# State-space and attention mixer, memory attention, and product-key expert layer

A Trainium2 kernel in Tile, and a series of changes to it. Each change is traced through the code, then its result is given.

`front` normalises the tokens, runs a state-space scan, interleaves attention heads with its gated unit and the memory projections in the sequence given by `PLAN`, and then applies memory attention. `peer` finds expert indices and gates, evaluates all experts densely for token blocks 1 to 3, and gathers expert rows for block 0. Nearly every weight matrix passes through `load_split`, which forms an F32R pair `hi` and `lo` so that `mm3`, or `v_phase` itself, can build each product from three matmuls. Tiles share slots by tag: `wraw`, `whi` and `wlo` for weights, "g", "s" and "a" for the eight PSUM banks, `t2`, `t4`, `act`, `b8` and `p8` for data. The scheduler orders engines by tracked reads and writes, and a tile's slot is released after all its accessors.

## The inputs

The reference program's inputs, by name, type and shape:

~~~text
x: float32 [1, 512, 1024]
mem: float32 [1, 256, 1024]
norm_mix_g: float32 [1, 1024]
w_in: float32 [1, 1024, 2048]
att_q_g: float32 [1, 64]
att_k_g: float32 [1, 64]
rel_bias: float32 [1, 8, 192]
ssm_lam_re: float32 [1, 32, 64]
ssm_lam_im: float32 [1, 32, 64]
ssm_log_step: float32 [1, 32]
ssm_b_re: float32 [1, 32, 64, 16]
ssm_b_im: float32 [1, 32, 64, 16]
ssm_c_re: float32 [1, 32, 16, 64]
ssm_c_im: float32 [1, 32, 16, 64]
ssm_d: float32 [1, 32, 16]
ssm_w_glu: float32 [1, 512, 512]
ssm_b_glu: float32 [1, 512]
att_out_g: float32 [1, 512]
ssm_out_g: float32 [1, 512]
w_out: float32 [1, 1024, 1024]
norm_mem_g: float32 [1, 1024]
norm_memkv_g: float32 [1, 1024]
w_mem_q: float32 [1, 1024, 1024]
w_mem_k: float32 [1, 1024, 1024]
w_mem_v: float32 [1, 1024, 1024]
mem_q_g: float32 [1, 256]
mem_k_g: float32 [1, 256]
w_mem_o: float32 [1, 1024, 1024]
norm_peer_g: float32 [1, 1024]
w_peer_q: float32 [1, 1024, 2048]
peer_keys: float32 [1, 8, 2, 128, 128]
peer_u: float32 [1, 16384, 1024]
peer_v: float32 [1, 16384, 1024]
~~~

## The kernel

This version passes the check below. Parts that the changes do not touch are left out, as marked.

~~~python
from contextlib import ExitStack
import numpy as np
import concourse.bass as bass
import concourse.tile as tile
from concourse import mybir
from concourse.masks import make_identity
F32 = mybir.dt.float32
F32R = mybir.dt.float32r
BF16 = mybir.dt.bfloat16
FP16 = mybir.dt.float16
I32 = mybir.dt.int32
U32 = mybir.dt.uint32
AF = mybir.ActivationFunctionType
OP = mybir.AluOpType
AX = mybir.AxisListType
PSUM = bass.MemoryType.PSUM
DRAM = bass.MemoryType.DRAM
EPS = 1e-6
NEG = -1e30
NEG_BIG = -3.0e38
TWO_PI = 6.283185307179586
C1 = 6.28125
C2 = 0.0019350051879882812
C3 = TWO_PI - C1 - C2
MAGIC = 12582912.0
VEC = {}
_o = 0
for _n, _w in (("gatt", 4), ("gssm", 4), ("bglu", 4), ("gmq", 2), ("gmk", 2), ("gaq", 1), ("gak", 1),
               ("lstep", 16), ("lre", 16), ("lim", 16)):
    VEC[_n] = (_o, _w)
    _o += _w
NVEC = _o
NB8 = 10
PLAN = 'im012kK34g5v6V7'
POG = 0
LK = "g"
LV = "gv"
LO = "gv"
LM = "g"
LG = "v"
LQ = "g"
NSB = 3
NPT = 3
QT = 'ggaaagga'
NT_ = "s"
OT = "ss"
BANKS = {"g": 2, "s": 2, "a": 4}
class Ctx:
    pass
def setup(tc, es):
# ... lines 51 to 54 left out
    pool = lambda n, **k: es.enter_context(tc.tile_pool(name=n, **k))
    c.cp, c.ps, c.wp, c.tp, c.dr = (pool("cp", bufs=1), pool("ps", bufs=1, space=PSUM), pool("wp", bufs=1),
                                    pool("tmp", bufs=2), pool("dr", bufs=1, space=DRAM))
    V, S, G, P = c.V, c.S, c.G, c.P
    c.ident = c.cp.tile([128, 128], F32, name="ident")
    make_identity(nc, c.ident)
    c.eps = c.cp.tile([128, 1], F32, name="eps")
    G.memset(c.eps, EPS)
    c.ones = c.cp.tile([128, 2], F32, name="ones")
    G.memset(c.ones, 1.0)
    c.mhalf = c.cp.tile([128, 4], F32, name="mhalf")
    G.memset(c.mhalf, -0.5)
    c.X0 = c.cp.tile([128, 1024], F32, name="X0")
    c.h2 = c.dr.tile([4, 128, 1024], F32, name="h2")
    def pst(tag, name):
        return c.ps.tile([128, 512], F32, tag="ps" + tag, name=name, bufs=BANKS[tag])
    def t2(name, w=512, dt=F32):
        return c.tp.tile([128, w], dt, tag="t2", name=name, bufs=6)
    def t4(name, dt=F32, w=1024):
        return c.tp.tile([128, w], dt, tag="t4", name=name, bufs=4)
    def small(name, shape, dt=F32, bufs=4):
        return c.tp.tile(shape, dt, tag=name, name=name, bufs=bufs)
    def p8(shape, name, dt):
        return c.cp.tile(shape, dt, tag="p8", name=name, bufs=4)
    def vc(name, i=None):
        o, w = VEC[name]
        return c.vec[:, o:o + w] if i is None else c.vec[:, o + i:o + i + 1]
    def load_split(src, leng=None):
        if isinstance(leng, str):
            c.alt += 1
            leng = None if leng[c.alt % len(leng)] == "v" else G
        sh = list(src.shape)
        raw = c.wp.tile(sh, F32, tag="wraw", name="wraw", bufs=3)
        nc.sync.dma_start(raw, src)
        hi = c.wp.tile(sh, F32R, tag="whi", name="whi", bufs=4)
        lo = c.wp.tile(sh, F32R, tag="wlo", name="wlo", bufs=4)
        S.activation(hi, raw, AF.Copy)
        leng = leng or V
        ins = leng.tensor_tensor(lo, raw, hi, op=OP.subtract).ins
        if leng is G:
            c.lo_ins = ins
        c.split_ins = ins
        return hi, lo
    def rpow(dst, src, scale):
        n = src.shape[1]
        v = small("rv", [128, 4])
        V.tensor_scalar(v[:, :n], src, scale, EPS, op0=OP.mult, op1=OP.add)
        G.tensor_tensor(dst, v[:, :n], c.mhalf[:, :n], op=OP.pow)
    def mm3(out, lhs, rhs, first, last):
        P.matmul(out, lhs[0], rhs[0], start=first, stop=False)
        P.matmul(out, lhs[0], rhs[1], start=False, stop=False)
        P.matmul(out, lhs[1], rhs[0], start=False, stop=last)
    def gemmT(out, src, XT, leng=None):
        w = load_split(src, leng)
        for k in range(8):
            mm3(out, [t[:, k] for t in w], [t(k) for t in XT], k == 0, k == 7)
    def gemmT2(outs, srcs, XT, halves, leng=None):
        ws = [load_split(s, leng) for s in srcs]
        for h in halves:
            t_ = slice(h * 256, h * 256 + 256)
            for out, w in zip(outs, ws):
                for k in range(8):
                    mm3(out[:, t_], [t[:, k] for t in w], [t(k)[:, t_] for t in XT], k == 0, k == 7)
    def gemmN(srcs, XT, blocks, evac, k0=0, leng=None):
        ws = [[load_split(s, leng or G) for s in col] for col in srcs]
        for b in blocks:
            for ct, col in enumerate(ws):
                pv = pst("g", "pv")
                nk = 2 * len(col)
                for k in range(nk):
                    mm3(pv, [t(k0 + k)[:, b * 128:(b + 1) * 128] for t in XT], [t[:, k % 2] for t in col[k // 2]],
                        k == 0, k == nk - 1)
                evac(b, ct, pv)
    def gemmK(srcs, XT, blocks, evac, tag="g", leng=None):
        pvs = [pst(tag, "pv") for _ in blocks]
        for i, s in enumerate(srcs):
            w = load_split(s, leng or G)
            for b, pv in zip(blocks, pvs):
                for k in range(2):
                    mm3(pv, [t(2 * i + k)[:, b * 128:(b + 1) * 128] for t in XT], [t[:, k] for t in w],
                        i == 0 and k == 0, i == len(srcs) - 1 and k == 1)
        for b, pv in zip(blocks, pvs):
            evac(b, 0, pv)
    def norm_T(src, blocks, gain, hl, keep=None, gb=None):
        if gb is None:
            gb = t4("gb")
            nc.sync.dma_start(gb, gain.partition_broadcast(128))
        for b in blocks:
            xn = t4("xn")
            ss = small("nss", [128, 2])
            S.activation(xn, src(b), AF.Square, accum_out=ss[:, 0:1])
            rpow(ss[:, 1:2], ss[:, 0:1], 1.0 / 1024)
            V.scalar_tensor_tensor(xn, src(b), ss[:, 1:2], gb, op0=OP.mult, op1=OP.mult)
            if keep:
                keep(b, xn)
            for half in range(2):
                pt = pst("s", "ntp")
                for q in range(4):
                    k = half * 4 + q
                    P.transpose(pt[:, q * 128:(q + 1) * 128], xn[:, k * 128:(k + 1) * 128], c.ident)
                pt3 = pt.rearrange("p (k t) -> p k t", k=4)
                hi, lo = hl[0].part(half, b), hl[1].part(half, b)
                S.activation(hi, pt3, AF.Copy)
                c.nt_ins = V.tensor_tensor(lo, pt3, hi, op=OP.subtract).ins
    for f in (pst, t2, t4, small, p8, vc, load_split, rpow, mm3, gemmT, gemmT2, gemmN, gemmK, norm_T):
        setattr(c, f.__name__, f)
    return c
class Rows:
    def __init__(self, make, name, w=512):
        self.make, self.name, self.w, self.n, self.tl = make, name, w, 2048 // w, {}
    def tile(self, i):
        if i not in self.tl:
            self.tl[i] = self.make([128, self.n, self.w], f"{self.name}{i}", F32R)
        return self.tl[i]
    def __call__(self, k):
        return self.tile(k // self.n)[:, k % self.n]
    def part(self, half, b):
        k = half * 4
        return self.tile(k // self.n)[:, k % self.n:k % self.n + 4, b * 128:(b + 1) * 128]
def pair(make, name, w=512):
    return Rows(make, name + "h", w), Rows(make, name + "l", w)
def front(tc, I, c):
    nc, V, S, G, P, cp, tp = c.nc, c.V, c.S, c.G, c.P, c.cp, c.tp
    pst, t2, t4, small, vc, rpow, mm3, gemmT, gemmN, norm_T = (
        c.pst, c.t2, c.t4, c.small, c.vc, c.rpow, c.mm3, c.gemmT, c.gemmN, c.norm_T)
    ident, ones, load_split = c.ident, c.ones, c.load_split
    with tc.tile_pool(name="f1", bufs=1) as f1:
        def b8(shape, name, dt=F32):
            return f1.tile(shape, dt, tag="b8", name=name, bufs=NB8)
        def fx(name, shape, dt=F32):
            return f1.tile(shape, dt, name=name)
        c.vec = fx("vec", [128, NVEC])
        xr = I["x"].rearrange("(b p) d -> b p d", p=128)
        def load_x(h, gb=None):
            for b in range(4):
                nc.sync.dma_start(h[b // 2][:, b % 2], xr[b])
                if b == 0 and gb is not None:
                    nc.sync.dma_start(gb, I["gmix"].partition_broadcast(128))
            return lambda b: h[b // 2][:, b % 2]
# ... lines 194 to 200 left out
        AR = tab[:, 7, 0:128].rearrange("p (a g j) -> p a g j", a=2, g=16)
        XT = pair(c.p8, "XT")
        norm_T(x, range(4), None, XT, gb=gb)
        Us = c.dr.tile([4, 512, 128], F32, name="Us")
# ... lines 205 to 227 left out
        T = G.tensor_tensor
        def cmul(T, or_, oi, ar, ai, br, bi, t0, t1):
            T(t0, ar, br, op=OP.mult)
            T(t1, ai, bi, op=OP.mult)
            T(or_, t0, t1, op=OP.subtract)
            T(t0, ar, bi, op=OP.mult)
            T(t1, ai, br, op=OP.mult)
            T(oi, t0, t1, op=OP.add)
# ... lines 236 to 284 left out
        BB = c.X0.rearrange("p (a g c) -> p a g c", a=2, g=16)
# ... lines 286 to 291 left out
        def diag(T, dst, x, y, op):
            for a in range(2):
                r = slice(64 * a, 64 * a + 64)
                G.memset(dst[r, :, 64 * (1 - a):64 * (1 - a) + 64], 0.0)
                T(dst[r, :, r].rearrange("p g (j c) -> p g j c", j=4), x[r], y[r], op=op)
        def w4(n, g=16):
            return t4(n)[:, :g * 64].rearrange("p (g j c) -> p g j c", g=g, j=4)
# ... lines 299 to 341 left out
        def make_Mn(hf):
            s_ = slice(hf * 8, hf * 8 + 8)
            T = V.tensor_tensor if hf == 0 else G.tensor_tensor
# ... lines 345 to 393 left out
        XX = []
        def a2(name):
            return f1.tile([128, 512], F32, tag="asb", name=name, bufs=NSB)
        def p2(name):
            return f1.tile([128, 512], F32, tag="apt", name=name, bufs=NPT)
        def scan(q, MT):
            pb = [pst("s", "pb") for _ in range(2)]
            s_ = slice(q * 4, q * 4 + 4)
            v3 = lambda a: a.rearrange("p (g c) -> p g c", g=4)
            for h in range(2):
                for z in range(4):
                    P.matmul(pb[h][:, z * 128:(z + 1) * 128], MT[h][:, q % 2 * 4 + z], Ug[:, q * 4 + z], start=True, stop=True)
            X = t4("XX").rearrange("p (h g c) -> p h g c", h=2, g=4)
            XX.append(X)
            G.memset(X[:, :, :, 0:1], 0.0)
            br, bi = v3(pb[0]), v3(pb[1])
            tr, ti = Tr[:, s_], Ti[:, s_]
            x0, x1, zr_, zi_ = [v3(f(n_)) for n_, f in (("x0", p2), ("x1", p2), ("zr", a2), ("zi", a2))]
            V.tensor_tensor(x0, br, tr, op=OP.mult)
            V.tensor_tensor(x1, bi, ti, op=OP.mult)
            V.tensor_tensor(zr_, x0, x1, op=OP.add)
            V.tensor_tensor(x0, bi, tr, op=OP.mult)
            V.tensor_tensor(x1, br, ti, op=OP.mult)
            V.tensor_tensor(zi_, x0, x1, op=OP.subtract)
            for z in (zr_, zi_):
                for g in range(4):
                    V.tensor_tensor_scan(z[:, g], mag4[:, q * 4 + g:q * 4 + g + 1].broadcast_to([128, 128]), z[:, g], 0.0,
                                         op0=OP.mult, op1=OP.add)
            n_ = slice(0, 127)
            T = V.tensor_tensor
            T(x0, zr_, tr, op=OP.mult)
            T(x1, zi_, ti, op=OP.mult)
            T(X[:, 0, :, 1:128], x0[:, :, n_], x1[:, :, n_], op=OP.subtract)
            T(x0, zr_, ti, op=OP.mult)
            T(x1, zi_, tr, op=OP.mult)
            T(X[:, 1, :, 1:128], x0[:, :, n_], x1[:, :, n_], op=OP.add)
        def readout(q):
            py = pst("s", "py")
            for z in range(4):
                g = q * 4 + z
                X = XX[q]
                o = py[:, z * 128:(z + 1) * 128]
                P.matmul(o, Mx[:, g], Ug[:, g], start=True, stop=False)
                P.matmul(o, CAr[:, g], X[:, 0, z], start=False, stop=False)
                P.matmul(o, CAi[:, g], X[:, 1, z], start=False, stop=True)
            S.activation(Ug[:, q * 4:q * 4 + 4].rearrange("p g c -> p (g c)"), py, AF.Copy)
        yT = []
        def relay():
            Ys = c.dr.tile([32, 16, 4, 128], F32, name="Ys")
            for a in range(2):
                for j in range(4):
                    (nc.sync if j % 2 else nc.scalar).dma_start(
                        Ys.rearrange("(g a) ch j c -> a j ch g c", a=2)[a, j], Ug[64 * a + 16 * j:64 * a + 16 * j + 16])
            yT.append(b8([128, 4, 512], "yT"))
            nc.scalar.dma_start(yT[0], Ys.rearrange("(m g) ch j c -> (g ch) m (j c)", m=4))
        qk = [b8([128, 4, 512], n_) for n_ in ("qT", "kT")]
        gq8 = fx("gq8", [128, 1])
        V.tensor_scalar(gq8, vc("gaq", 0), 0.125, None, op0=OP.mult)
        ind = fx("ind", [128, 4, 8])
        nc.sync.dma_start(ind, I["ind"])
        sel, selr = t2("sel")[:8], f1.tile([8, 512], F32R, tag="bt", name="selr", bufs=2)
        nc.sync.dma_start(sel, I["sel"])
        V.tensor_copy(selr, sel)
        pns = []
        for i in range(2):
            pn = pst("a", "pn")
            for m in range(4):
                pq = pst("g", "pq")
                gemmT(pq, I["w_qk"][i * 4 + m], XT, G)
                sq = t2("sq")
                S.activation(sq, pq, AF.Square)
                S.activation(qk[i][:, m], pq, AF.Copy, scale=vc("gak", 0) if i else gq8)
                P.matmul(pn[:8], ind[:, m], sq, start=m == 0, stop=m == 3)
            pns.append(pn)
            if i == 0:
                local()
                MT = min_T(0, Mn)
                scan(0, MT)
            else:
                scan(1, MT)
                Mn = make_Mn(1)
                readout(0)
                readout(1)
                MT = min_T(1, Mn)
                scan(2, MT)
        rhl = []
        for pn in pns:
            vr, rs, nw = [t2(n_)[:8] for n_ in ("vr", "rs", "nw")]
            V.tensor_scalar(vr, pn[:8], 1.0 / 64, EPS, op0=OP.mult, op1=OP.add)
            S.activation(rs, vr, AF.Ln)
            S.activation(rs, rs, AF.Exp, scale=-0.5)
            V.tensor_tensor(nw, rs, rs, op=OP.mult)
            V.tensor_tensor(nw, nw, vr, op=OP.mult)
            V.tensor_scalar(nw, nw, -0.5, 1.5, op0=OP.mult, op1=OP.add)
            V.tensor_tensor(rs, rs, nw, op=OP.mult)
            rh, rl = t2("rh", 512, F32R)[:8], t2("rl", 512, F32R)[:8]
            V.tensor_copy(rh, rs)
            V.tensor_tensor(rl, rs, rh, op=OP.subtract)
            rhl.append((rh, rl))
        vN = b8([128, 4, 512], "vN")
        gemmN([[I["w_v"][i] for i in range(4)]], XT, range(4), lambda b, ct, p: S.activation(vN[:, b], p, AF.Copy), leng=V)
        scan(3, MT)
        readout(2)
        readout(3)
        relay()
        for i, (rh, rl) in enumerate(rhl):
            for m in range(4):
                pbc = pst("a", "pbc")
                P.matmul(pbc, selr[:, m * 128:(m + 1) * 128], rh, start=True, stop=False)
                P.matmul(pbc, selr[:, m * 128:(m + 1) * 128], rl, start=False, stop=True)
                V.tensor_tensor(qk[i][:, m], qk[i][:, m], pbc, op=OP.mult)
        M = []
        def mem_in():
            M.extend(pair(c.p8, "M", 256))
            me = c.p8([128, 2, 1024], "me", F32)
            nc.scalar.dma_start(me, I["mem"].rearrange("(b p) d -> p b d", p=128))
            norm_T(lambda b: me[:, b], range(2), I["gkv"], M)
        mkv = {}
        def mem_k(ct):
            if ct == 0:
                mkv["kN"] = b8([128, 2, 1024], "kN")
                mkv["ks"] = small("ks", [128, 2, 4], bufs=1)
            kN, ks = mkv["kN"], mkv["ks"]
            def ev(b, _, p):
                S.activation(kN[:, b, ct * 512:(ct + 1) * 512], p, AF.Copy)
                for e in range(2):
                    S.activation(t2("kj")[:, :256], p[:, e * 256:(e + 1) * 256], AF.Square,
                                 accum_out=ks[:, b, ct * 2 + e:ct * 2 + e + 1])
            c.gemmK([I["w_mk"][ct * 4 + i] for i in range(4)], M, range(2), ev, leng=LK)
            if ct == 0:
                return
            mkT = mkv["k"] = b8([128, 8, 256], "mkT")
            dg = []
            for b in range(2):
                rk = small("rk", [128, 4])
                rpow(rk, ks[:, b], 1.0 / 256)
                d_ = t2("dg").rearrange("p (h t) -> p h t", h=4)
                V.tensor_tensor(d_, ident.unsqueeze(1).broadcast_to([128, 4, 128]),
                                rk.unsqueeze(2).broadcast_to([128, 4, 128]), op=OP.mult)
                dg.append(d_)
            for hd in range(4):
                pk = pst("g", "pk")
                for m in range(2):
                    for b in range(2):
                        P.matmul(pk[:, m * 256 + b * 128:m * 256 + (b + 1) * 128], kN[:, b, hd * 256 + m * 128:hd * 256 + (m + 1) * 128],
                                 dg[b][:, hd], start=True, stop=True)
                for m in range(2):
                    S.activation(mkT[:, hd * 2 + m], pk[:, m * 256:(m + 1) * 256], AF.Copy, scale=vc("gmk", m))
        def mem_v(ct):
            if ct == 0:
                mkv["v"] = b8([128, 2, 1024], "mv")
            c.gemmK([I["w_mv"][ct * 4 + i] for i in range(4)], M, range(2),
                  lambda b, _, p: S.activation(mkv["v"][:, b, ct * 512:(ct + 1) * 512], p, AF.Copy), leng=LV)
        mix = pair(c.p8, "mix")
        rst = fx("rst", [128, 2, 4])
        def glu_in():
            yT.extend(b8([128, 4, 512], n, F32R) for n in ("yh", "yl"))
            S.activation(yT[0], yT[0], AF.Gelu)
            for m in range(4):
                S.activation(yT[1][:, m], yT[0][:, m], AF.Copy)
                V.tensor_tensor(yT[2][:, m], yT[0][:, m], yT[1][:, m], op=OP.subtract)
        def glu():
            yh, yl = yT[1:]
            sqs = t2("sqs")
# ... lines 558 to 579 left out
            rpow(rst[:, 1], pss[:, 0:8].rearrange("p (b t) -> p b t", t=2)[:, :, 0], 1.0 / 512)
        att = b8([128, 4, 512], "att")
        def att_head(h):
            qT, kT = qk
            r_ = slice((h % 2) * 64, (h % 2) * 64 + 64)
            bt = f1.tile([128, 512], F32, tag="bt", name="bt", bufs=2)
            nc.sync.dma_start(bt, I["bt"][h])
            G.memset(bt[0:64, 448:512], NEG)
            po = pst("g" if h < POG else "s", "po")
            sm = small("asm", [128, 2, 4])
            for grp in ((3,), (2,), (0, 1)):
                pS = pst("a", "pS")
                sb = a2("asb")
                pt = p2("apt")
                o = 0
                for b in grp:
                    n = 128 * (b + 1)
                    P.matmul(pS[:, o:o + n], qT[r_, h // 2, b * 128:(b + 1) * 128], kT[r_, h // 2, :n], start=True, stop=True)
                    V.tensor_tensor_reduce(sb[:, o:o + n], pS[:, o:o + n], bt[:, 512 - n:512], -1.0, -NEG_BIG, OP.add, OP.min, sm[:, 0, b:b + 1])
                    c.exp_ins = S.activation(sb[:, o:o + n], sb[:, o:o + n], AF.Exp, bias=sm[:, 0, b:b + 1], scale=-1.0, accum_out=sm[:, 1, b:b + 1]).ins
                    o += n
                for kb in range(o // 128):
                    P.transpose(pS[:, kb * 128:(kb + 1) * 128], sb[:, kb * 128:(kb + 1) * 128], ident)
                V.tensor_copy(pt[:, :o], pS[:, :o])
                o = 0
                for b in grp:
                    for kb in range(b + 1):
                        P.matmul(po[:, b * 64:(b + 1) * 64], pt[:, o:o + 128], vN[:, kb, h * 64:(h + 1) * 64],
                                 start=kb == 0, stop=kb == b)
                        o += 128
            V.reciprocal(sm[:, 1], sm[:, 1])
            V.tensor_tensor(att[:, :, h * 64:(h + 1) * 64], po[:, :256].rearrange("p (b d) -> p b d", b=4),
                            sm[:, 1].unsqueeze(2).broadcast_to([128, 4, 64]), op=OP.mult)
        todo = {"m": mem_in, "i": glu_in, "g": glu, "k": lambda: mem_k(0), "K": lambda: mem_k(1), "v": lambda: mem_v(0), "V": lambda: mem_v(1)}
        for o in PLAN:
            att_head(int(o)) if o.isdigit() else todo[o]()
        sums = small("sums", [128, 4])
        for b in range(4):
            junk = t2("aj")
            S.activation(junk, att[:, b], AF.Square, accum_out=sums[:, b:b + 1])
            pT = pst("s", "paT")
            for k in range(4):
                P.transpose(pT[:, k * 128:(k + 1) * 128], att[:, b, k * 128:(k + 1) * 128], ident)
            for k in range(4):
                s_ = pT[:, k * 128:(k + 1) * 128]
                d_ = slice(b * 128, (b + 1) * 128)
                S.activation(mix[0](k)[:, d_], s_, AF.Copy, scale=vc("gatt", k))
                V.scalar_tensor_tensor(mix[1](k)[:, d_], s_, vc("gatt", k), mix[0](k)[:, d_], op0=OP.mult, op1=OP.subtract)
        rpow(rst[:, 0], sums, 1.0 / 512)
        x = load_x([b8([128, 2, 1024], f"h{i}") for i in range(2)])
        for part in (1, 0):
            def add(b, ct, p):
                o = x(b)[:, ct * 512:(ct + 1) * 512]
                V.scalar_tensor_tensor(o, p, rst[:, part, b:b + 1], o, op0=OP.mult, op1=OP.add)
            gemmN([[I["w_out"][ct * 4 + part * 2 + i] for i in range(2)] for ct in range(2)], mix, range(4), add, k0=part * 4, leng=LO)
        H = pair(c.p8, "H")
        norm_T(x, range(4), I["gmem"], H)
        mkT, mv = mkv["k"], mkv["v"]
        O = pair(b8, "O")
        def mem_head(hd):
            mq = t4("mq").rearrange("p (m t) -> p m t", m=2)
            pn = pst(NT_, "pmn")
            pqs = [pst(QT[hd * 2 + m], "pmq") for m in range(2)]
# ... lines 643 to 645 left out
            for m in range(2):
                pq = pqs[m]
                if hd:
                    gemmT(pq, I["w_mq"][hd * 2 + m], H, LQ)
# ... lines 650 to 662 left out
            for b in range(4):
# ... lines 664 to 669 left out
                pe = t2("mpe")[:, :256]
                S.activation(pe, pS[:, :256], AF.Exp, bias=mx, scale=rq[:, b:b + 1], accum_out=se)
                V.reciprocal(se, se)
                V.tensor_scalar(pe, pe, se, None, op0=OP.mult)
# ... lines 674 to 677 left out
            for m in range(2):
                po = pst(OT[m], "pmo")
                for kb in range(2):
                    P.matmul(po, mv[:, kb, hd * 256 + m * 128:hd * 256 + (m + 1) * 128], pTs[:, kb], start=kb == 0, stop=kb == 1)
                S.activation(O[0](hd * 2 + m), po, AF.Copy)
                V.tensor_tensor(O[1](hd * 2 + m), po, O[0](hd * 2 + m), op=OP.subtract)
        hs = [mem_head(hd) for hd in range(4)]
# ... lines 685 to 691 left out
        for part in range(2):
            def add(b, ct, p):
                o = x(b)[:, ct * 512:(ct + 1) * 512]
                V.tensor_tensor(o, p, o, op=OP.add)
            gemmN([[I["w_mo"][ct * 4 + part * 2 + i] for i in range(2)] for ct in range(2)], O, order, add, k0=part * 4, leng=LM)
        def keep0(b, xn):
            nc.scalar.dma_start(c.h2[b], x(b))
            if b == 0:
                V.tensor_copy(c.X0, xn)
        c.PT = pair(c.p8, "PT")
        norm_T(x, order, I["gpeer"], c.PT, keep0)
NT = 384
LEAD = 28
NSPILL = 14
FREE = 18
POOLU = 12
HOLD = 10
IOH = 2
ULV = (8,)
KS = 2
H0 = 2
SLACK = 4
WTP = 1
LATE = (6, 18, 30)
PREP = (1, 3)
SPLIT = 42
GSC = 32768.0
ROWS = ((0, 1, 16), (1, 1, 8), (2, 2, 5), (4, 4, 3), (8, 8, 1))
NC_ = sum(n * w for _, n, w in ROWS)
IOX = bass.IndirectOffsetOnAxis
def peer(tc, I, c, out):
    nc, V, S, G, P = c.nc, c.V, c.S, c.G, c.P
    pst, t2, t4, mm3, ident, load_split, h2 = c.pst, c.t2, c.t4, c.mm3, c.ident, c.load_split, c.h2
    PTh, PTl = c.PT
    with tc.tile_pool(name="pp", bufs=1) as pp, tc.tile_pool(name="tq", bufs=2) as tq:
        def s8(shape, name):
            return pp.tile(shape, F32, tag="s8", name=name, bufs=4)
        def act_tile(name):
            return pp.tile([128, NT], F32, tag="act", name=name, bufs=LEAD + 3)
        keys = s8([128, 16, 128], "keys")
        nc.scalar.dma_start(keys, I["keys"])
        iob = pp.tile([128, NC_, 16], BF16, name="iob")
        ioz = pp.tile([128, 128, 2], FP16, name="ioz")
        def iota(t, n, w):
            with tc.issue_after(c.lo_ins):
                G.iota(t, pattern=[[1, n], [0, w]], base=0, channel_multiplier=0, allow_small_or_imprecise_dtypes=True)
        ORDER = (1, 2, 3, 0)
        top, ex = [pp.tile([128, 4, 8, 16], F32, name=n) for n in ("top", "ex")]
        gt = top
        gs = pp.tile([128, 4, 8], F32, name="gs")
        ei = pp.tile([128, 128], I32, name="ei")
        late = {}
        S0 = c.dr.tile([6, 128, NT], F32, name="S0")
        def queries(h):
# ... lines 746 to 749 left out
            for s in range(2):
                hs = h * 2 + s
                pq = pqs[s]
                if h:
                    c.gemmT(pq, I["w_pq"][hs], c.PT, G)
                qT = t2("pqT")
                S.activation(qT, pq, AF.Copy)
                pS = pst("a", "ppS").rearrange("p (b n) -> p b n", b=4)
                for i, b in enumerate(ORDER):
                    P.matmul(pS[:, i], qT[:, b * 128:(b + 1) * 128], keys[:, hs], start=True, stop=True)
                S.activation(early[:, s], pS[:, 0:2], AF.Copy)
                r = slice(hs % 3 * 128, hs % 3 * 128 + 128)
                for i in range(2):
                    if hs % 3 == 0:
                        late[i] = act_tile("scl")
                    S.activation(late[i][:, r], pS[:, 2 + i], AF.Copy)
                late[h, s, 0] = late[0][:, r]
                if hs % 3 == 2 or hs == 15:
# ... lines 768 to 770 left out
        def topk(h, scs, g):
            nb, b0 = len(scs[0]), (0, 2, 3)[g]
            tv = tq.tile([128, 2, nb, 16], F32, tag="tv", name="tv")
            ti = tq.tile([128, 2, nb, 16], U32, tag="ti", name="ti")
            for s in range(2):
                for b in range(nb):
                    sb = scs[s][b]
                    V.max(tv[:, s, b, 0:8], sb)
                    V.max_index(ti[:, s, b, 0:8], tv[:, s, b, 0:8], sb)
                    V.match_replace(sb, tv[:, s, b, 0:8], sb, NEG_BIG)
                    V.max(tv[:, s, b, 8:16], sb)
                    V.max_index(ti[:, s, b, 8:16], tv[:, s, b, 8:16], sb)
            tf = tq.tile([128, 2, nb, 16], F32, tag="tf", name="tf")
            S.activation(tf[:, 0], ti[:, 0], AF.Copy, scale=128.0)
            S.activation(tf[:, 1], ti[:, 1], AF.Copy)
            ca = tq.tile([128, nb, NC_], F32, tag="ca", name="ca")
            cx = tq.tile([128, nb, NC_], F32, tag="cx", name="cx")
            o = 0
            for i0, n, w_ in ROWS:
                for src, dst in ((tv, ca), (tf, cx)):
                    sh = [128, nb, n, w_]
                    (V if dst is ca else G).tensor_tensor(
                        dst[:, :, o:o + n * w_].rearrange("p b (n w) -> p b n w", n=n),
                        src[:, 0, :, i0:i0 + n].unsqueeze(3).broadcast_to(sh),
                        src[:, 1, :, 0:w_].unsqueeze(2).broadcast_to(sh), op=OP.add)
                o += n * w_
            pi = tq.tile([128, nb, 16], U32, tag="pi", name="pi")
            pf = tq.tile([128, nb, 16], BF16, tag="pf", name="pf")
            for b in range(nb):
# ... lines 800 to 804 left out
                V.max_index(pi[:, b, 8:16], tb[:, 8:16], cb)
            S.activation(pf, pi, AF.Copy)
            for b in range(nb):
                sh = [128, NC_, 16]
                eq = tq.tile(sh, BF16, tag="eq", name="eq")
                ev = pp.tile([128, 16, NC_], F32, tag="ev", name="ev", bufs=1)
# ... lines 811 to 813 left out
        def gates(g):
            r = ((0, 2), (2, 3), (3, 4))[g]
            r = slice(*r)
            gt_, gs_ = gt[:, r], gs[:, r]
            V.tensor_copy(gs_, gt_[:, :, :, 0])
            V.tensor_tensor(gt_, gt_, gs_.unsqueeze(3).broadcast_to(gt_.shape), op=OP.subtract)
            S.activation(gt_, gt_, AF.Exp)
            V.tensor_reduce(gs_, gt_, axis=AX.X, op=OP.add)
            V.reciprocal(gs_, gs_)
            V.tensor_tensor(gt_, gt_, gs_.unsqueeze(3).broadcast_to(gt_.shape), op=OP.mult)
            if g == 2:
                V.tensor_copy(ei, ex[:, 3].rearrange("p h k -> p (h k)"))
        def topk_late(h, g):
            if g == 2:
                for hs in (h * 2, h * 2 + 1):
                    if hs % 3 == 0:
                        late[1] = act_tile("sc0")
                        n = min(16 - hs, 3) * 128
                        nc.sync.dma_start(late[1][:, :n], S0[hs // 3, :, :n])
                    late[h, hs % 2, 1] = late[1][:, hs % 3 * 128:hs % 3 * 128 + 128]
            topk(h, [[late[h, s, g - 1]] for s in range(2)], g)
# ... lines 835 to 844 left out
        dots = pp.tile([128, 128], F32, name="dots")
        a0 = c.X0
        def gather_block():
            for k in range(128):
                ug = t4("ug")
                G.indirect_dma_start(out=ug, out_offset=None, in_=I["peer_u"], in_offset=IOX(ap=ei[:, k:k + 1], axis=0))
                V.scalar_tensor_tensor(ug, ug, 1.0, c.X0, op0=OP.mult, op1=OP.mult, accum_out=dots[:, k:k + 1])
                if k % 16 == 15:
                    d = dots[:, k - 15:k + 1]
                    S.activation(d, d, AF.Gelu)
                    V.tensor_tensor(d, d, gt[:, 3, k // 16], op=OP.mult)
                yield
            nc.sync.dma_start(a0, h2[0])
            for k in range(128):
                vg = t4("vg")
                G.indirect_dma_start(out=vg, out_offset=None, in_=I["peer_v"], in_offset=IOX(ap=ei[:, k:k + 1], axis=0))
                V.scalar_tensor_tensor(a0, vg, dots[:, k:k + 1], a0, op0=OP.mult, op1=OP.add)
                yield
            nc.sync.dma_start(out[0:128], a0)
        Wd = c.dr.tile([32, 128, 12, 4, 32], F32, name="Wd")
        prepared = {}
        indices = {}
        def split_numbers(b):
            fi = t2("f12", 256).rearrange("p (a k) -> p a k", a=2)
            xe = ex[:, b].rearrange("p h k -> p (h k)")
            V.tensor_scalar(fi[:, 0], xe, -63.5, 0.0078125, op0=OP.add, op1=OP.mult)
            V.tensor_scalar(fi[:, 0], fi[:, 0], MAGIC, None, op0=OP.add)
            V.tensor_scalar(fi[:, 0], fi[:, 0], MAGIC, None, op0=OP.subtract)
            V.scalar_tensor_tensor(fi[:, 1], fi[:, 0], -128.0, xe, op0=OP.mult, op1=OP.add)
            indices[b] = fi
        def prepare(b):
            fi = indices[b]
            pt = pst("a", "wtp")
            P.transpose(pt[:, 0:128], fi[:, 0], ident)
            P.transpose(pt[:, 128:256], fi[:, 1], ident)
            P.transpose(pt[:, 256:384], gt[:, b].rearrange("p h k -> p (h k)"), ident)
            iT = tq.tile([128, 64, 2, 2], FP16, tag="iT", name="iT")
            V.tensor_copy(iT.rearrange("p q a z -> p a q z"), pt[:, 0:256].rearrange("p (a q z) -> p a q z", a=2, z=2))
            gp = [tq.tile([128, 128], FP16, tag=f"gp{i}", name=f"gp{i}") for i in range(2)]
            V.tensor_scalar(gp[0], pt[:, 256:384], GSC, None, op0=OP.mult)
            V.scalar_tensor_tensor(gp[1], pt[:, 256:384], GSC, gp[0], op0=OP.mult, op1=OP.subtract)
            prepared[b] = iT, gp
        def build_w():
            for b in range(3):
                sh = [128, 4, 128, 2]
                for sb in range(4):
                    if (b, sb) == PREP:
                        prepare(2)
                    iT, gp = prepared[b]
                    stg = [s8([128, 64, 32], "stg") for _ in range(2)]
                    for q in range(4):
                        AE = t4("oAE", FP16, 2048).rearrange("p (x i z) -> p x i z", x=8, z=2)
                        AE4 = AE.rearrange("p (q a) i z -> p q a i z", a=2)
                        A, E = AE4[:, :, 1], AE4[:, :, 0]
                        B = [t2(n, 1024, FP16).rearrange("p (q i z) -> p q i z", q=4, z=2) for n in ("oB0", "oB1")]
                        t0 = sb * 32 + q * 8
                        p0 = t0 // 2
                        sh2 = [128, 8, 128, 2]
                        c.w_ins = V.tensor_tensor(AE, ioz.unsqueeze(1).broadcast_to(sh2),
                                                  iT[:, p0:p0 + 4].rearrange("p q a z -> p (q a) z").unsqueeze(2).broadcast_to(sh2),
                                                  op=OP.is_equal).ins
                        for i in range(2):
                            V.tensor_tensor(B[i], E, gp[i][:, t0:t0 + 8].rearrange("p (q z) -> p q z", z=2).unsqueeze(2).broadcast_to(sh), op=OP.mult)
                        for hf in range(2):
                            pw = pst("a", "pw")
                            for z in range(4):
                                for i in range(2):
                                    c.pw_ins = P.matmul(pw[:, z * 128:(z + 1) * 128], A[:, hf * 2 + z // 2, :, z % 2], B[i][:, hf * 2 + z // 2, :, z % 2],
                                                        start=i == 0, stop=i == 1).ins
                            for e in range(2):
                                S.activation(stg[e][:, :, q * 8 + hf * 4:q * 8 + hf * 4 + 4].rearrange("p i t -> p t i"),
                                             pw.rearrange("p (t i) -> p t i", t=4)[:, :, e * 64:e * 64 + 64], AF.Copy, scale=1.0 / GSC)
                            yield
                    for e in range(2):
                        nc.sync.dma_start(Wd[e * 16:e * 16 + 16, :, b * 4 + sb].rearrange("j i c t -> i j (c t)"),
                                          stg[e].rearrange("p (j c) t -> p j (c t)", c=4))
        acts = {}
        wts = {}
        UORDER = [*range(128 - NSPILL, 128), *range(128 - NSPILL)]
        Ad = c.dr.tile([NSPILL, 128, NT], F32, name="Ad")
        def u_steps(j):
            n = UORDER[j]
            w = load_split(I["ut"][n], G if j < POOLU else V)
            pa = pst("s", "pa")[:, :NT]
            for k in range(8):
                mm3(pa, [t[:, k] for t in w], [PTh(k)[:, 128:], PTl(k)[:, 128:]], k == 0, k == 7)
                if k < 7 and (k + 1) % KS == 0:
                    yield
            a = act_tile("act")
            S.activation(a, pa, AF.Gelu)
            if j < NSPILL:
                nc.scalar.dma_start(Ad[j], a)
            else:
                acts[n] = a
            yield
        def u_phase(n):
            for _ in u_steps(n):
                pass
        acc = []
        def load_wt(i):
            wts[i] = wt = s8([128, 12, 128], "wt")
            nc.scalar.dma_start(wt, Wd[i].rearrange("i s c t -> i s (c t)"))
        def v_phase(n):
            if not acc:
                acc.extend(pst("a" if i < 4 else "g", "acc") for i in range(6))
            if n == 0:
                load_wt(0)
            wt = wts[n // 4]
            v = load_split(I["pv"][n])
            a = acts.pop(n)
            ah = t2("ah", NT, F32R)
            al = t2("al", NT, F32R)
            z = n % 4
            V.tensor_tensor(a.rearrange("p (s t) -> p s t", t=32), a.rearrange("p (s t) -> p s t", t=32),
                            wt[:, :, z * 32:z * 32 + 32], op=OP.mult)
            c.ah_ins = S.activation(ah, a, AF.Copy).ins
            if n % 4 == WTP and n + 4 < 128:
                with tc.issue_after(c.ah_ins):
                    load_wt(n // 4 + 1)
            if 0 <= n + 3 - (128 - NSPILL) < NSPILL:
                with tc.issue_after(c.ah_ins):
                    acts[n + 3] = act_tile("act")
                    nc.scalar.dma_start(acts[n + 3], Ad[n + 3 - (128 - NSPILL)])
            c.v_ins = V.tensor_tensor(al, a, ah, op=OP.subtract).ins
            for b in range(3):
                for (l, r) in ((ah, 0), (ah, 1), (al, 0)):
                    for d in range(2):
                        P.matmul(acc[b * 2 + d], l[:, b * 128:(b + 1) * 128], v[r][:, d * 512:(d + 1) * 512],
                                 start=n == 0 and l is ah and r == 0, stop=n == 127 and l is al)
        gw = build_w()
        gg = gather_block()
        for b in range(2):
            split_numbers(b)
            prepare(b)
        for n in range(FREE):
            u_phase(n)
        steps = (None for n in range(FREE, LEAD + NSPILL) for _ in u_steps(n))
        done = 0
        for q in range(96):
            next(gw)
            if q in LATE:
                i = LATE.index(q)
                with tc.issue_after(c.w_ins):
                    gates(1) if i == H0 else topk_late(8 - H0 + i, 1)
            if q == SPLIT:
                split_numbers(2)
            with tc.issue_after(c.pw_ins):
                while done < (q + 1) * (8 // KS) * (LEAD + NSPILL - FREE) // 96:
                    next(steps)
                    done += 1
        for _ in gw:
            pass
        due = 0
        res = []
        for n in range(128):
            if n + LEAD + NSPILL < 128:
                u_phase(n + LEAD + NSPILL)
            v_phase(n)
            if 1 <= n < 9:
# ... lines 1004 to 1012 left out
            if n > HOLD:
                due += 256 * (2 if n + LEAD + NSPILL < 128 else 1) / (256 - LEAD - NSPILL - 2 * HOLD - SLACK)
            while due >= 1:
                due -= 1
# ... lines 1017 to 1026 left out
    def c(a):
        return np.ascontiguousarray(a)
    def wT(w):
        k = w.shape[0] // 128
        return c(w.reshape(k, 128, w.shape[1] // 128, 128).transpose(2, 1, 0, 3))
    def wN(w):
        return c(w.reshape(w.shape[0] // 256, 2, 128, w.shape[1] // 512, 512).transpose(3, 0, 2, 1, 4)
                 .reshape(-1, 128, 2, 512))
    def col(v):
        return v.reshape(-1, 128).T
# ... lines 1037 to 1065 left out
def body(tc, I, out):
    I["pv"] = I["peer_v"].rearrange("(c i) d -> c i d", c=128)
    with ExitStack() as es:
        c = setup(tc, es)
        front(tc, I, c)
        peer(tc, I, c, out)
def kernel(**inputs):
# ... lines 1073 to 1076 left out
    for name, a in lay(inputs).items():
        arrays[f"in_{name}_dram"] = a
        I[name] = nc.dram_tensor(f"in_{name}_dram", a.shape, mybir.dt.from_np(a.dtype), kind="ExternalInput").ap()
    out = nc.dram_tensor("out_0_dram", (512, 1024), F32, kind="ExternalOutput").ap()
# ... lines 1081 to 1085 left out
~~~

## The check

Each version is built for the chip and then run in the instruction-level simulator with its race detector on. The run must end, and the outputs must be finite and agree with the reference within bounds. A version can fail by a data race (a PSUM bank conflict among them), a semaphore race, a deadlock, NaN or inf, wrong values, a read of memory that it has not written, or a refusal by the build. The simulator fills memory that was never written with NaN and refuses most reads of bytes that still belong to an earlier tile. Tile gives a tile its slot at its first write; tiles of one tag take their slots in the order in which the code first writes them, while other ready work may be reordered; a deadlock over slots is found when the kernel is built.

## Change 1, to the kernel above

~~~diff
--- before.py
+++ after.py
@@ -33,7 +33,7 @@
 NB8 = 10
 PLAN = 'im012kK34g5v6V7'
 POG = 0
-LK = "g"
+LK = "v"
 LV = "gv"
 LO = "gv"
 LM = "g"
@@ -459,7 +459,7 @@
             pn = pst("a", "pn")
             for m in range(4):
                 pq = pst("g", "pq")
-                gemmT(pq, I["w_qk"][i * 4 + m], XT, G)
+                gemmT(pq, I["w_qk"][i * 4 + m], XT, V)
                 sq = t2("sq")
                 S.activation(sq, pq, AF.Square)
                 S.activation(qk[i][:, m], pq, AF.Copy, scale=vc("gak", 0) if i else gq8)
@@ -703,8 +703,7 @@
 NT = 384
 LEAD = 28
 NSPILL = 14
-FREE = 18
-POOLU = 12
+FREE = 12
 HOLD = 10
 IOH = 2
 ULV = (8,)
@@ -781,8 +780,8 @@
                     V.max(tv[:, s, b, 8:16], sb)
                     V.max_index(ti[:, s, b, 8:16], tv[:, s, b, 8:16], sb)
             tf = tq.tile([128, 2, nb, 16], F32, tag="tf", name="tf")
-            S.activation(tf[:, 0], ti[:, 0], AF.Copy, scale=128.0)
-            S.activation(tf[:, 1], ti[:, 1], AF.Copy)
+            G.tensor_scalar(tf[:, 0], ti[:, 0], 128.0, None, op0=OP.mult)
+            G.tensor_copy(tf[:, 1], ti[:, 1])
             ca = tq.tile([128, nb, NC_], F32, tag="ca", name="ca")
             cx = tq.tile([128, nb, NC_], F32, tag="cx", name="cx")
             o = 0
@@ -924,8 +923,8 @@
         Ad = c.dr.tile([NSPILL, 128, NT], F32, name="Ad")
         def u_steps(j):
             n = UORDER[j]
-            w = load_split(I["ut"][n], G if j < POOLU else V)
-            pa = pst("s", "pa")[:, :NT]
+            w = load_split(I["ut"][n], G if j < FREE else V)
+            pa = pst("g" if j % 2 and j < LEAD + NSPILL else "s", "pa")[:, :NT]
             for k in range(8):
                 mm3(pa, [t[:, k] for t in w], [PTh(k)[:, 128:], PTl(k)[:, 128:]], k == 0, k == 7)
                 if k < 7 and (k + 1) % KS == 0:
~~~

The change moves the lo splits for LK and w_qk to the Vector engine and the tf conversions to GpSimd, cuts FREE to 12 in place of POOLU, and alternates early pa tiles between "g" and "s". Two things are to be checked: whether every "g" pa is released before acc takes those banks, and whether tf holds the exact ti values before the cx additions read it.

In `u_steps` an odd j below LEAD + NSPILL = 42 names "g", so 21 tiles, j = 1 to 41, rotate through two banks. Twelve phases run first. The other 30 yield four times each, and at q = 95 the bound is 96 * 4 * 30 // 96 = 120, so every Gelu through j = 41 is traced before `v_phase(0)` creates acc. Phase 42 takes "s". The two "g" tiles of acc get their banks at their first matmul, which waits for the release of pa 39 and 41 after `S.activation(a, pa, AF.Gelu)`. These Gelus need act slots, and 28 unspilled tiles fit in 31, so none of them waits on acc.

`V.max_index` fills ti with indices 0 to 127. Times 128 the largest is 16256, below 2^24, so fp32 holds it exactly. Both conversions and the five cx additions run on GpSimd, and tracked dependencies order ti, tf and cx. By the Trainium skill, page GPSIMD Engine Reference, each core serves its own 16 partitions, so an addition reads what its own core converted.

Verdict: it passes the check.

Result: the version passed the check.

## Change 2, on top of change 1

~~~diff
--- before.py
+++ after.py
@@ -780,8 +780,8 @@
                     V.max(tv[:, s, b, 8:16], sb)
                     V.max_index(ti[:, s, b, 8:16], tv[:, s, b, 8:16], sb)
             tf = tq.tile([128, 2, nb, 16], F32, tag="tf", name="tf")
-            G.tensor_scalar(tf[:, 0], ti[:, 0], 128.0, None, op0=OP.mult)
-            G.tensor_copy(tf[:, 1], ti[:, 1])
+            S.activation(tf[:, 0], ti[:, 0], AF.Copy, scale=128.0)
+            S.activation(tf[:, 1], ti[:, 1], AF.Copy)
             ca = tq.tile([128, nb, NC_], F32, tag="ca", name="ca")
             cx = tq.tile([128, nb, NC_], F32, tag="cx", name="cx")
             o = 0
~~~

The change moves the two conversions of ti into tf, in topk, from GpSimd to ScalarE activations with Copy. Two things are to be checked: whether the activations turn the unsigned indices into exact float values in tf, including the factor 128, and whether the GpSimd additions into cx wait for both halves of tf in the early and the topk_late calls.

`V.max_index` writes ti[:, s, b, 0:8] and ti[:, s, b, 8:16] for both s and every b, so all 16 columns are written before the conversion. The searched list is 128 wide, so an index lies in 0 to 127. The Trainium skill, page ScalarE: Activation LUTs, states that an activation computes func(scale * in + bias) with FP32 inside. Copy with scale 128.0 therefore gives at most 16256, and the other half at most 127. Both are whole numbers below 2^24, held exactly in the F32 tile tf.

Each of the five `ROWS` makes one GpSimd addition into cx, reading `src[:, 0, :, i0:i0 + n]` and `src[:, 1, :, 0:w_]`. These overlap the outputs of both activations, so each addition gets a tracked dependency on both, whether nb is 2 or 1. In the `topk_late` calls of the build loop, `tc.issue_after(c.w_ins)` binds only Vector instructions, because `c.w_ins` is a Vector instruction. The activations follow it through ti. `c.w_ins` was traced earlier and reads only iT and ioz, so no wait leads back to the tf of this call.

Verdict: it passes the check.

Result: the version passed the check.

## Change 3, on top of change 1

~~~diff
--- before.py
+++ after.py
@@ -924,7 +924,7 @@
         def u_steps(j):
             n = UORDER[j]
             w = load_split(I["ut"][n], G if j < FREE else V)
-            pa = pst("g" if j % 2 and j < LEAD + NSPILL else "s", "pa")[:, :NT]
+            pa = pst("s", "pa")[:, :NT]
             for k in range(8):
                 mm3(pa, [t[:, k] for t in w], [PTh(k)[:, 128:], PTl(k)[:, 128:]], k == 0, k == 7)
                 if k < 7 and (k + 1) % KS == 0:
~~~

The change makes u_steps take every pa tile from the "s" banks, where early odd steps took theirs from "g". Two things are to be checked: whether two "s" banks serve the interleaved u_steps without a cyclic wait on slots, and whether each pa is fully read by its Gelu activation before a later start=True matmul reuses that bank.

`steps` runs one `u_steps` generator to its end before starting the next. Within a phase, the 8 * 3 = 24 matmuls and `S.activation(a, pa, AF.Gelu)` are all traced before the next pa is created. Every wait for one of the two "s" slots thus points back to earlier code. The build loop's pa matmuls sit behind `c.pw_ins`, which needs the one-hot tiles and an "a" bank, neither of which depends on pa. The Gelu needs an act slot, and the 28 unspilled tiles fit in LEAD + 3 = 31. The waits close no circle.

A pa is 384 fp32 columns, 1536 bytes, inside one 2 KiB bank. A later pa takes the bank of a released one, whose release depends on all accessors, the Gelu included. So the matmul with `k == 0` and start=True comes after that read. The Trainium skill, page PSUM — Partial Sum Buffer, says such a start clears the bits of its own bank only. The pw matmuls interleaved at the yields use "a" banks, so they leave the open pa sum intact.

Verdict: it passes the check.

Result: the version passed the check.

## Change 4, on top of change 1

~~~diff
--- before.py
+++ after.py
@@ -459,7 +459,7 @@
             pn = pst("a", "pn")
             for m in range(4):
                 pq = pst("g", "pq")
-                gemmT(pq, I["w_qk"][i * 4 + m], XT, V)
+                gemmT(pq, I["w_qk"][i * 4 + m], XT, G)
                 sq = t2("sq")
                 S.activation(sq, pq, AF.Square)
                 S.activation(qk[i][:, m], pq, AF.Copy, scale=vc("gak", 0) if i else gq8)
~~~

The change returns the subtraction that forms lo for the w_qk weights from the Vector engine to GpSimd. Two things are to be checked: whether the whi and wlo slots are released in an order that GpSimd's other work around local, make_Mn and scan can meet, and whether c.lo_ins names an instruction that leaves every later issue_after edge free of a cycle.

Each of the eight `gemmT` calls for w_qk makes one `load_split` and then 24 matmuls, which, with the subtraction's read of hi, are all the readers of its whi and wlo. They are traced before the next split, so a wait for one of the four slots of either tag always points to earlier matmuls and subtractions. Those matmuls need XT, finished by `norm_T`, and one of two "g" banks, freed by the Square and Copy activations on pq. The subtraction needs only raw, hi and its slot. None of this needs a result of `scan`, whose memset of X is other GpSimd work, or of `make_Mn(1)`, which comes after the eight splits. Code order is therefore one order that the GpSimd queue can follow.

With `leng is G`, each split sets `c.lo_ins`. The w_mo splits, under `LM = "g"`, set it again at the end of `front`, and `iota` in `peer` reads the attribute when called. It finds a w_mo split or a newer one. An `issue_after` edge always runs from an instruction already traced to one traced later, so it agrees with code order and closes no cycle as long as every slot wait points to earlier code too.

Verdict: it passes the check.

Result: the version passed the check.

## Change 5, to the kernel above

~~~diff
--- before.py
+++ after.py
@@ -714,7 +714,6 @@
 WTP = 1
 LATE = (6, 18, 30)
 PREP = (1, 3)
-SPLIT = 42
 GSC = 32768.0
 ROWS = ((0, 1, 16), (1, 1, 8), (2, 2, 5), (4, 4, 3), (8, 8, 1))
 NC_ = sum(n * w for _, n, w in ROWS)
@@ -863,17 +862,13 @@
             nc.sync.dma_start(out[0:128], a0)
         Wd = c.dr.tile([32, 128, 12, 4, 32], F32, name="Wd")
         prepared = {}
-        indices = {}
-        def split_numbers(b):
+        def prepare(b):
             fi = t2("f12", 256).rearrange("p (a k) -> p a k", a=2)
             xe = ex[:, b].rearrange("p h k -> p (h k)")
             V.tensor_scalar(fi[:, 0], xe, -63.5, 0.0078125, op0=OP.add, op1=OP.mult)
             V.tensor_scalar(fi[:, 0], fi[:, 0], MAGIC, None, op0=OP.add)
             V.tensor_scalar(fi[:, 0], fi[:, 0], MAGIC, None, op0=OP.subtract)
             V.scalar_tensor_tensor(fi[:, 1], fi[:, 0], -128.0, xe, op0=OP.mult, op1=OP.add)
-            indices[b] = fi
-        def prepare(b):
-            fi = indices[b]
             pt = pst("a", "wtp")
             P.transpose(pt[:, 0:128], fi[:, 0], ident)
             P.transpose(pt[:, 128:256], fi[:, 1], ident)
@@ -924,7 +919,7 @@
         Ad = c.dr.tile([NSPILL, 128, NT], F32, name="Ad")
         def u_steps(j):
             n = UORDER[j]
-            w = load_split(I["ut"][n], G if j < POOLU else V)
+            w = load_split(I["ut"][n], G if j < FREE else V)
             pa = pst("s", "pa")[:, :NT]
             for k in range(8):
                 mm3(pa, [t[:, k] for t in w], [PTh(k)[:, 128:], PTl(k)[:, 128:]], k == 0, k == 7)
@@ -973,9 +968,8 @@
                                  start=n == 0 and l is ah and r == 0, stop=n == 127 and l is al)
         gw = build_w()
         gg = gather_block()
-        for b in range(2):
-            split_numbers(b)
-            prepare(b)
+        prepare(0)
+        prepare(1)
         for n in range(FREE):
             u_phase(n)
         steps = (None for n in range(FREE, LEAD + NSPILL) for _ in u_steps(n))
@@ -986,8 +980,6 @@
                 i = LATE.index(q)
                 with tc.issue_after(c.w_ins):
                     gates(1) if i == H0 else topk_late(8 - H0 + i, 1)
-            if q == SPLIT:
-                split_numbers(2)
             with tc.issue_after(c.pw_ins):
                 while done < (q + 1) * (8 // KS) * (LEAD + NSPILL - FREE) // 96:
                     next(steps)
~~~

The change folds split_numbers into prepare, dropping the earlier SPLIT point, and forms lo on GpSimd for all FREE leading u phases rather than the first POOLU. Two things are to be checked: whether prepare(2) obtains a t2 slot for fi and reads a finished ex[:, 2] at PREP, and whether the added GpSimd splits leave whi and wlo slots without a cyclic wait.

`build_w` yields once per hf, so each (b, sb) takes 8 steps, and PREP = (1, 3) is reached at step (4 + 3) * 8 = 56. `topk_late(6, 1)` and `topk_late(7, 1)` are traced at q = 6 and 18 and `gates(1)` at q = 30, so the reads of ex[:, 2] and gt[:, 2] in `prepare(2)` depend on writes already traced. fi takes one of six t2 slots. The build loop's oB0 and oB1 are read by matmuls traced before step 56, so a slot comes free. fi's last readers, two transposes, follow inside `prepare`, ahead of the next oB0. iT has two slots: block 0's last use is at step 30, so block 2 can join block 1.

With FREE = 18, the subtractions for j = 12 to 17 also go to GpSimd. Each needs raw, hi and one of four wlo slots, freed by 8 of the 24 matmuls traced before the next `load_split`. Those matmuls need one of two "s" banks, freed by a Gelu. Fourteen of the 18 act tiles go on to Ad, and four stay in 31 slots. Every wait points to earlier code.

Verdict: it passes the check.

Result: the version passed the check.
